# A change to a kernel

A Trainium2 kernel in raw Bass. Each change is traced through the code before it is run; then its result is given, and at the end why.

## The inputs

From the reference program:

~~~python
D_MODEL = 1024
BATCH = 1
SEQ = 512
DEPTH = 1
CHUNK = 64
QBLK = 128
N_MIXERS = 4
N_MEM = 256
ATT_HEADS = 16
ATT_HD = D_MODEL // ATT_HEADS
ML_HEADS = 4
ML_DK = D_MODEL // 2 // ML_HEADS
ML_DV = D_MODEL // ML_HEADS
GLA_HEADS = 4
GLA_DK = D_MODEL // 2 // GLA_HEADS
GLA_DV = D_MODEL // GLA_HEADS
GLA_RANK = 16
GLA_TAU = 16.0
XA_HEADS = 4
XA_HD = D_MODEL // XA_HEADS
D_FF = 2816
CONV_W = 3
DN_ALPHA = (2.0 * DEPTH) ** 0.25
DN_BETA = (8.0 * DEPTH) ** -0.25
LN_EPS = 1e-5
RMS_EPS = 1e-6
FOX_F_BIAS = 2.0
ML_F_BIAS = 3.0
SB_IN = 3 * D_MODEL
FOX_IN = 3 * D_MODEL + ATT_HEADS
ML_WIDTHS = [ML_HEADS * ML_DK, ML_HEADS * ML_DK, ML_HEADS * ML_DV, ML_HEADS * ML_DV, ML_HEADS, ML_HEADS]
GLA_WIDTHS = [GLA_HEADS * GLA_DK, GLA_HEADS * GLA_DK, GLA_HEADS * GLA_DV, GLA_HEADS * GLA_DV, GLA_RANK]
F32 = jnp.float32
HEAD_A = 64
N_HEADS_A = 8
C_A = N_HEADS_A * HEAD_A
R_DECAY = 64
R_ICLR = 64
R_VRES = 32
GN_EPS = HEAD_A * 1e-5
C_B = 512
C_C = 512
N_POOL_GROUPS = 4
def setup_inputs(seed=0):
    out = dict(first_inputs(seed))
    for name, value in second_inputs(seed + 1).items():
        if name != "x":
            out[name + "_2"] = value
    return out
def setup_inputs(seed=0):
    import zlib
    import numpy as np
    out = dict(_drawn_inputs(seed))
    spreads = {}
    factors = {'ffn_conv_b': 4.148,
     'rwkv_w_up_2': 28.766,
     'rwkv_a0_2': 4.333,
     'rwkv_k_k_2': 13.595,
     'rwkv_gn_b_2': 7.606,
     'rwkv_k_a_2': 2.693}
    for name, (base, spread) in spreads.items():
        noise = np.random.default_rng([zlib.crc32(name.encode()), seed]).standard_normal(out[name].shape)
        drawn = base * np.exp(spread * noise) if base else spread * noise
        out[name] = __import__('jax').numpy.asarray(drawn.astype(out[name].dtype))
    for name, factor in factors.items():
        out[name] = (out[name] * factor).astype(out[name].dtype)
    return out
~~~

## The kernel

This version passes the check below. Parts that the changes do not touch are left out, as marked.

~~~python
import numpy as np
from contextlib import ExitStack
import concourse.bass as bass
from concourse import mybir
F32 = mybir.dt.float32
F32R = mybir.dt.float32r
ALU = mybir.AluOpType
ACT = mybir.ActivationFunctionType
P = 128
SEQ = 512
MEM = 256
D = 1024
KB = D // P
# ... lines 14 to 16 left out
D_FF = 2816
FFB = D_FF // P
# ... lines 19 to 28 left out
UNIT = 8 * P
# ... lines 30 to 32 left out
U0, _u = {}, 0
for _name, _n in STAGE_UNITS:
    U0[_name] = _u
    _u += _n
UNITS = _u
UNITS_OF = dict(STAGE_UNITS)
DOWN_UNITS = 3
RING = 4
AHEAD = 3
EXTRA = tuple(U0["up"] + n for n in range(4)) + (U0["rwkv"] + 4, U0["rwkv"] + 5)
EXTRA_PLACES = 4
XA_KEYS = [1 + 4 * h + 2 * max(h - 1, 0) for h in range(XA_HEADS)]
# ... lines 45 to 51 stand in the diff
MV_UNITS = [[5, 7, 9, 11], [13, 14, 15, 16]]
FIRST_Q, FIRST_K = 12, 17
# ... lines 54 to 72 left out
LEVELS = [1, 2, 4, 8, 16, 32]
NL = len(LEVELS) - 1
HB = 64
CONST_WIDTHS = [("ident", P), ("mean", P), ("heads", P), ("strict", P),
                ("levels", (len(LEVELS) + 1) * HB), ("scan", SEQ)]
C0, _c = {}, 0
for _name, _n in CONST_WIDTHS:
    C0[_name] = _c
    _c += _n
CONST = _c
POOL_WINDOWS = (2, 4, 8, 16)
REGION = {0: (0, 512), 3: (512, 128), 1: (640, 384), 2: (1024, 256)}
SCORES = 1280
QUERIES = {3: (0, 512), 2: (512, 384), 0: (896, 128), 1: (1024, 256)}
QB = KB // 2
HS = SEQ // 2
PE_TILES, POOL_TILES, DVE_TILES = (1, 3, 5), (0, 2, 4), (6, 7)
OUT_PLACE = PE_TILES + POOL_TILES + DVE_TILES
def build_block(nc, w, xT, memT, vec, const, small, pool_count, outT):
    ctx = ExitStack()
    with ctx:
        def sem(name):
            return ctx.enter_context(nc.semaphore(name))
        def at(name, shape, kb, dt=F32):
            assert -2 * RING <= kb and BASE + int(kb * 1024) + 4 * int(np.prod(shape[1:])) <= nc.sbuf_usable_end, name
            return nc.alloc_sbuf_tensor_at(name, shape, dt, offset=BASE + int(kb * 1024))
        BASE = SCRATCH + 128 + 2 * RING * 1024
        w_lo = at("w_lo", [P, RING, UNIT], -2 * RING, F32R)
        stage = at("stage", [P, RING, UNIT], -2 * RING)
        w_hi = at("w_hi", [P, RING, UNIT], 2 * RING, F32R)
        H = at("H", [P, KB, SEQ], 32)
        x_hi = at("x_hi", [P, KB, SEQ], 48, F32R)
        x_lo = at("x_lo", [P, KB, SEQ], 64, F32R)
        Y = at("Y", [P, KB, SEQ], 80)
        con = at("con", [P, C0["levels"]], 96)
# ... lines 108 to 115 left out
        A0 = 115.5
# ... lines 117 to 147 left out
        soft_sum = at("soft_sum", [P, XA_HEADS, NS], A0 + 80.25)
        f_hi = at("f_hi", [P, FFB, SEQ], A0, F32R)
# ... lines 150 to 155 stand in the diff
        gcol = at("gcol", [P, 5, KB], A0 + 96)
        gmean = at("gmean", [P, 3], A0 + 96.25)
# ... lines 158 to 164 left out
        levels = at("levels", [P, len(LEVELS) + 1, HB], 26)
        scan_keep = at("scan_keep", [P, SEQ], 29.5)
# ... lines 167 to 220 left out
        s_hi = [at(f"s_hi{n}", [P, UNIT // 2], kb, F32R) for n, kb in enumerate(S_AT)]
        s_lo = [at(f"s_lo{n}", [P, UNIT // 2], kb + 2, F32R) for n, kb in enumerate(S_AT)]
        s_val = [at(f"s_val{n}", [P, UNIT // 2], kb + 2) for n, kb in enumerate(S_AT)]
        gates = at("gates", [P, 4, SEQ], A0 + 80)
        bt = at("bt", [P, 4, SEQ], 105.5)
# ... lines 226 to 231 stand in the diff
            return 4 + 2 * (j % 2) + part
        def SIG_MADE(part, j):
            return 4 * (j // 2) + 2 * part + j % 2 + 1
# ... lines 235 to 242 left out
        def V(name, j=0):
            return vcol[:, bass.ds(V0[name] + j, 1)]
        ident = C("ident")
# ... lines 246 to 260 left out
        UP_HALVES = 4
# ... lines 262 to 265 left out
        HALF = [slice(0, SEQ // 2), slice(SEQ // 2, SEQ)]
# ... lines 267 to 272 left out
        landed = [sem(f"landed{j}") for j in range(RING)]
# ... lines 274 to 278 left out
        whi_made = sem("whi_made")
        wlo_made = sem("wlo_made")
        unit_done = sem("unit_done")
        evac = sem("evac")
# ... lines 283 to 288 left out
        EV0 = {}
# ... lines 290 to 294 left out
        CREDIT = 2
# ... lines 296 to 306 left out
        BEFORE = {s: {n: sum(list(c.values())[:k]) for k, n in enumerate(c)} for s, c in EACH.items()}
# ... lines 308 to 320 left out
        h_made = sem("h_made")
# ... lines 322 to 344 left out
        ff_conv = sem("ff_conv")
        ff_tap = sem("ff_tap")
        ff_sig = sem("ff_sig")
# ... lines 348 to 353 stand in the diff
        rw_shifted_s = sem("rw_shifted")
# ... lines 355 to 367 left out
        levels_in_s = sem("levels_in")
# ... lines 369 to 421 left out
        t_made_s = sem("t_made")
        t_hi_s = sem("t_hi")
        t_lo_s = sem("t_lo")
        st_sum_s = sem("st_sum")
        st_hi_s = sem("st_hi")
        st_lo_s = sem("st_lo")
        st_done_s = sem("st_done")
        st_copy_s = sem("st_copy")
# ... lines 430 to 499 left out
        def _(pe):
            pe.sem_inc(unit_done, CREDIT)
            def product(out, u, slot, hi, lo, ready=None, blocks=8, k0=0, last_k=None, done=True, between=None):
                pe.wait_ge(wlo_made, 2 * u + 1)
                for k in range(blocks):
                    if k == 4:
                        pe.wait_ge(wlo_made, 2 * u + 2)
                    if between is not None and k in between:
                        between[k]()
                    if ready is not None:
                        pe.wait_ge(*ready(k))
                    if slot is None:
                        wh, wl = unit_hi(u)[:, k * P:(k + 1) * P], unit_lo(u)[:, k * P:(k + 1) * P]
                    else:
                        wh, wl = w_hi[:, slot, k * P:(k + 1) * P], w_lo[:, slot, k * P:(k + 1) * P]
                    first = k0 + k == 0
                    end = k0 + k == (blocks - 1 if last_k is None else last_k)
                    pe.matmul(out, wl, hi(k), start=first, stop=False)
                    pe.matmul(out, wh, lo(k), start=False, stop=False)
                    mm = pe.matmul(out, wh, hi(k), start=False, stop=end)
                if done:
                    mm.then_inc(unit_done, 1)
# ... lines 522 to 777 left out
            def xo_half(t, half, between):
                u, o = U0["xo"] + t, ps[:, XO_BANK[half][t], HALF[half]]
                for k in range(KB):
# ... lines 781 to 784 left out
                    wh, wl = unit_hi(u)[:, k * P:(k + 1) * P], unit_lo(u)[:, k * P:(k + 1) * P]
# ... lines 786 to 794 left out
                tile("xo", t, o_rows, o_rows_lo)
# ... lines 796 to 800 left out
            def halves(u0, banks, key, half, order, ahead):
# ... lines 802 to 811 left out
                for at_n, (n, k) in enumerate(order):
# ... lines 813 to 815 left out
                    if first_n[n] == at_n and not half:
                        pe.wait_ge(wlo_made, 2 * u + 1)
                    if k == 4 and not half:
                        pe.wait_ge(wlo_made, 2 * u + 2)
# ... lines 820 to 831 left out
            pe.wait_ge(evac, EV0["up"] + CREDIT)
            halves(U0["up"], range(UP_BANKS), "xo", 0, UP_FIRST,
                   {UP_FIRST.index((2, 0)): xo_y_read(9),
                    UP_FIRST.index((3, 0)): xo_y_read(10),
                    UP_FIRST.index((0, 5)): lambda: xo_sums(1, [0]),
                    UP_FIRST.index((0, 6)): lambda: xo_sums(1, [1])})
# ... lines 838 to 851 stand in the diff
                            lambda k: f_hi[:, 8 * c + k, :], lambda k: f_lo[:, 8 * c + k, :],
                            (lambda k: (ff_made, 8 * c + k + 3)) if first else None,
                            blocks=min(8, FFB - 8 * c), k0=8 * c, last_k=FFB - 1,
                            between=between if c == DOWN_UNITS - 1 else None)
            pe.wait_ge(ff_conv, UP_BANKS + 2 * FFB - 3)
            down_tile(0, U0["down"], 0, first=True)
            pe.wait_ge(ff_conv, UP_BANKS + 2 * FFB)
            pe.wait_ge(evac, EV0["down"] + CREDIT)
# ... lines 860 to 867 left out
            def joint_early():
                for at_n, src in ((MU, acc), (VAR, acc2), (GB, acc5), (GY, acc4), (ROOT2, acc3)):
                    pe.matmul(joint_place(1, at_n), C("mean"), src[:, HALF[1]], start=at_n in (MU, GB, GY), stop=False,
                              skip_group_check=True)
            def joint_late(src, table):
                for at_n, m in table:
                    pe.matmul(joint_place(1, at_n), m, src, start=False, stop=True, skip_group_check=True).then_inc(sums_done, 1)
# ... lines 875 to 880 left out
            def down_half(half):
                for c in range(DOWN_UNITS):
                    u = U0["down"] + DOWN_UNITS * (KB - 1) + c
                    for k in range(min(8, FFB - 8 * c)):
# ... lines 885 to 889 left out
                        wh, wl = unit_hi(u)[:, k * P:(k + 1) * P], unit_lo(u)[:, k * P:(k + 1) * P]
# ... lines 891 to 1216 left out
            for j in range(CA):
                for c in range(2):
                    b = U0["pool"] + 2 * j + c
                    pe.wait_ge(evac, EV0["pool"] + 2 * j + c + CREDIT - 1)
# ... lines 1221 to 1230 left out
            def x_quarter(r, c):
                return lambda k: x_hi[:, QB * r + k, HALF[c]], lambda k: x_lo[:, QB * r + k, HALF[c]]
            def t_quarter(n):
                return lambda k: t_hi[n][:, k, :], lambda k: t_lo[n][:, k, :]
            def gate_pair(p, b, i=0, first=False):
                left, right = (slice(0, UNIT // 2), slice(UNIT // 2, UNIT))
                hi0, lo0, hi1, lo1 = (t[:, (b + d) % RING, :] for d in range(2) for t in (w_hi, w_lo))
# ... lines 1238 to 1244 stand in the diff
                pe.wait_ge(wlo_made, 24 * i + (2 * b + 2))
# ... lines 1246 to 1266 stand in the diff
                    pe.wait_ge(evac, EV0["branch"] + d + CREDIT - 1)
                    product(ps[:, b % 2 if d == 0 else 1 - b % 2, :], b + d, (b + d) % RING, x_rows, x_rows_lo)
                    if d == 0:
                        mix(CA - 1)
            def step(n, m, b, i=0, opening=None):
# ... lines 1272 to 1278 left out
                pe.wait_ge(wlo_made, 24 * i + 2 * (b + 3))
                slot = (b + 2) % RING
                for d in range(2):
                    for k in range(4):
                        kk = 4 * d + k
                        wh, wl = w_hi[:, slot, kk * P:(kk + 1) * P], w_lo[:, slot, kk * P:(kk + 1) * P]
                        hi, lo = ys_hi[:, CA * n + k, :], ys_lo[:, CA * n + k, :]
# ... lines 1286 to 1301 left out
        def _(act):
            act.preload_act_table_set("sigmoid_and_others")
            act.sem_inc(evac, CREDIT)
            def split_hi(b, i=0, step=0, parts=range(2)):
                if b in EXTRA:
                    act.wait_ge(extra_in[EXTRA.index(b) % EXTRA_PLACES], 16 * (EXTRA.index(b) // EXTRA_PLACES + 1))
                else:
                    beside = len([u for u in EXTRA if u < b and u % RING == b % RING])
                    act.wait_ge(landed[b % RING], 16 * (step // RING) * i + 16 * (b // RING + 1 - beside))
                for part in parts:
                    cols = slice(part * UNIT // 2, (part + 1) * UNIT // 2)
                    act.activation(unit_hi(b)[:, cols], unit_stage(b)[:, cols], ACT.Copy).then_inc(whi_made, 1)
# ... lines 1314 to 1341 left out
            def take_mem(u, bank, at=MEM):
                act.wait_ge(unit_done, u + CREDIT + 1)
                act.activation(mem_k[:, MK_UNITS.index(u), :], ps[:, bank, at:at + MEM], ACT.Copy).then_inc(evac, 1)
# ... lines 1345 to 1374 left out
                act.activation(o_hi[:, g, :], ps[:, bank, :], ACT.Copy).then_inc(sb_ohi, 1)
# ... lines 1376 to 1383 stand in the diff
                act.activation(norm_tile(n, "sqv")[:, p, :], Y[:, k, :], ACT.Square).then_inc(sq_made, 1)
# ... lines 1385 to 1401 left out
            def scale_shift(n):
                v = KB * NORMS[n]
                with act.Fori(0, KB) as k:
                    act.wait_ge(normed, k + 1 + BEFORE["normed"][n])
                    shift = V("ln_b", v + k)
                    act.activation(x_hi[:, k, :], Y[:, k, :], ACT.Identity, bias=shift).then_inc(xhi_made, 1)
                    act.activation(H[:, k, :], Y[:, k, :], ACT.Identity, bias=shift).then_inc(h_made, 1)
# ... lines 1409 to 1459 left out
            def xo_shift(half, k):
                cols, shift = HALF[half], V("ln_b", KB * NORMS["xo"] + k)
                act.wait_ge(normed, KB * half + k + 1 + BEFORE["normed"]["xo"])
                act.activation(x_hi[:, k, cols], Y[:, k, cols], ACT.Identity, bias=shift).then_inc(xhi_made, 1)
                act.activation(H[:, k, cols], Y[:, k, cols], ACT.Identity, bias=shift).then_inc(h_made, 1)
# ... lines 1465 to 1482 left out
            for k in range(KB):
# ... lines 1484 to 1521 stand in the diff
                if k >= 2:
# ... lines 1523 to 1541 left out
            def h_made_of(half, k):
                act.wait_ge(normed, KB * half + k + 1 + BEFORE["normed"]["down"])
                act.activation(H[:, k, HALF[half]], Y[:, k, HALF[half]], ACT.Identity,
                               bias=V("ln_b", KB * NORMS["down"] + k)).then_inc(h_made, 1)
            def x_hi_of(half, k):
                act.wait_ge(x_scaled, KB * half + k + 1)
                act.activation(x_hi[:, k, HALF[half]], Y[:, k, HALF[half]], ACT.Copy).then_inc(xhi_made, 1)
# ... lines 1549 to 1761 left out
            for j in range(CA):
                act.activation(rw_L[:, j, :], rw_L[:, j, :], ACT.Identity, bias=V("gn_b", j)).then_inc(gn_act_s, 1)
# ... lines 1764 to 1775 left out
            for j in range(4, 16):
# ... lines 1777 to 1785 left out
                if j == 8:
# ... lines 1787 to 1793 stand in the diff
            act.wait_ge(cv_lo_s, CA - 1)
# ... lines 1795 to 1815 left out
            def pair_hi(u, part):
                slot, cols = u % RING, slice(part * UNIT // 2, (part + 1) * UNIT // 2)
# ... lines 1818 to 1828 stand in the diff
                g = gates[:, 2 * (m % 2) + d, :]
# ... lines 1830 to 1845 left out
                third_hi(b + 4, 1)
# ... lines 1847 to 1859 stand in the diff
                    split_hi(b + 4)
# ... lines 1861 to 1918 left out
        def _(pool):
            def split_lo(b, i=0, step=0, parts=range(2)):
                for part in parts:
                    cols = slice(part * UNIT // 2, (part + 1) * UNIT // 2)
                    pool.wait_ge(whi_made, 2 * step * i + (2 * b + part + 1))
                    pool.tensor_tensor(unit_lo(b)[:, cols], unit_stage(b)[:, cols], unit_hi(b)[:, cols].bitcast(F32),
                                       ALU.subtract).then_inc(wlo_made, 1)
# ... lines 1926 to 1932 left out
            def split_x(n):
                with pool.Fori(0, KB) as k:
                    pool.wait_ge(h_made, k + 1 + BEFORE["h_made"][n])
# ... lines 1936 to 1944 left out
            def up_x_lo(half, k):
                pool.wait_ge(h_made, KB * half + k + 1 + BEFORE["h_made"]["xo"])
                pool.wait_ge(xhi_made, KB * half + k + 1 + BEFORE["xhi_made"]["xo"])
                pool.tensor_tensor(x_lo[:, k, HALF[half]], H[:, k, HALF[half]], x_hi[:, k, HALF[half]].bitcast(F32),
                                   ALU.subtract).then_inc(x_ready, 1)
            for half in range(2):
                for k in range(KB):
# ... lines 1952 to 1974 stand in the diff
                pool.tensor_tensor(x_lo[:, k, HALF[half]], Y[:, k, HALF[half]], x_hi[:, k, HALF[half]].bitcast(F32),
# ... lines 1976 to 2069 left out
            for j in range(CA):
                for c in range(2):
                    split_lo(U0["pool"] + 2 * j + c + AHEAD)
                    if j and c == 0:
                        pool_lo(j - 1)
            def pair_lo(p, n):
                u, part, after = ((0, 0, 3), (1, 1, 1), (0, 1, 4), (1, 0, 2))[n]
# ... lines 2077 to 2083 stand in the diff
                for n in range(4):
                    pair_lo(p, n)
            for p in range(2 * QB):
# ... lines 2087 to 2110 left out
            for half in range(2):
                for n, k in enumerate(POOL_TILES):
                    pool.wait_ge(fin0_s, KB // 2 * half + k // 2 + 1)
                    pool.tensor_tensor(outs[:, half, 3 + n, :], H[:, k, HALF[half]], Y[:, k, HALF[half]], ALU.add).then_inc(fin_p, 1)
        @block.vector
        def _(dve):
# ... lines 2117 to 2367 left out
            for k in range(KB):
                xo_scale(1, k)
                if k + 3 < KB:
# ... lines 2371 to 2390 stand in the diff
            link(dve.tensor_tensor(gcol[:, 0, :], lng, lng, ALU.mult))
            link(dve.scalar_tensor_tensor(out=gcol[:, 1, :], in0=lng, scalar=-2.0, in1=lnb, op0=ALU.mult, op1=ALU.mult))
# ... lines 2393 to 2601 left out
            def conv_out(t):
                B, Cc, Uu = (cb[:, t % 2, n, :] for n in range(3))
                tap = lambda n: V("conv_w", n * CA + t)
# ... lines 2605 to 2639 left out
            def whole(n, r, c):
                link(dve.tensor_tensor(t_val[n][:], x_hi[:, QB * r:QB * r + QB, HALF[c]].bitcast(F32),
                                       x_lo[:, QB * r:QB * r + QB, HALF[c]].bitcast(F32), ALU.add))
            def t_sums():
                whole(3, 0, 0)
# ... lines 2645 to 2659 stand in the diff
            conv_out(2)
            t_lows()
# ... lines 2662 to 2664 left out
            dve.sem_inc(st_sum_s, 4)
            dve.sem_inc(st_hi_s, 3)
            dve.sem_inc(st_lo_s, 3)
            dve.sem_inc(st_done_s, 4)
            dve.sem_inc(st_copy_s, 3)
            def pool_out(j):
                B = cb[:, j % 2, :, :]
                dve.wait_ge(pl_mm_s, j + 1)
                dve.wait_ge(evac, EV0["pool"] + 2 * j + 2 + CREDIT)
# ... lines 2674 to 2676 left out
            for j in range(CA):
                src = cb[:, j % 2, 0, :]
                dve.wait_ge(evac, EV0["pool"] + 2 * j + 1 + CREDIT)
# ... lines 2680 to 2691 left out
            def pair_sums(p):
                u = U0["branch"] + 3 * p
                A11, A12, A21, A22 = (stage[:, (u + d) % RING, h * UNIT // 2:(h + 1) * UNIT // 2] for d in range(2) for h in range(2))
# ... lines 2695 to 2716 stand in the diff
                g1 = gates[:, 2 * (p % 2) + 1, :].rearrange("p (h n) -> p h n", n=HS)
                dve.wait_ge(unit_done, U0["branch"] + 3 * p + 2 + CREDIT)
                dve.tensor_tensor(g1, g1, quarter[:, 4:5, :].to_broadcast([P, 2, HS]), ALU.add).then_inc(st_out_s, 1)
            pool_out(CA - 1)
            def taken(p):
# ... lines 2722 to 2726 left out
                for d in range(2):
                    g = 2 * (m % 2) + d
                    dve.wait_ge(evac, EV0["branch"] + 2 * p + d + 1 + CREDIT)
# ... lines 2730 to 2751 left out
            def last_scale(half, i):
                two = slice(2 * i, 2 * i + 2)
# ... lines 2754 to 2756 left out
            for half in range(2):
# ... lines 2758 to 2764 left out
                two = slice(KB - 2, KB)
                dve.tensor_tensor(outs[:, half, two, :], H[:, two, HALF[half]], Y[:, two, HALF[half]], ALU.add).then_inc(fin_s, 1)
_INS = ["w", "xT", "memT", "vec", "const", "small", "pool_count"]
def lay_out(i):
# ... lines 2769 to 2776 left out
    up = in_tiles(f(i["ffn_up"])[0])
    up = np.stack([up[:FFB], up[FFB:]], 1).reshape(2 * FFB, P, UNIT)
# ... lines 2779 to 2790 left out
    first = np.zeros((UNITS_OF["sb"], P, UNIT), np.float32)
# ... lines 2792 to 2794 left out
    first[V_UNITS], first[MV_UNITS] = values, mem_values
# ... lines 2796 to 2809 left out
    const = np.concatenate([
        np.eye(P, dtype=f32), np.full((P, P), 1.0 / D, f32), (r // HD_A == c // HD_A).astype(f32),
        (r < c).astype(f32),
        *[((r % HB // b % 2 == 0) & (c[:, :HB] // b == r % HB // b + 1)).astype(f32) for b in LEVELS],
        (r % HB == c[:, :HB]).astype(f32),
        np.broadcast_to((t % CH != 0).astype(f32), (P, SEQ))], 1)
# ... lines 2816 to 2833 left out
~~~

## The check

Each version is built for the chip and then run in the instruction-level simulator with its race detector on. The run must end, and the outputs must be finite and agree with the reference within bounds. A version can fail by a data race, a semaphore race, a deadlock, NaN or inf, wrong values, a read of memory that it has not written, or a refusal by the build. The simulator fills memory that was never written with NaN and refuses most reads of bytes that still belong to an earlier tile.

## Change 1, to the kernel above

~~~diff
--- before.py
+++ after.py
@@ -45,7 +45,7 @@
 XA_VALUES = [2 + 4 * min(h + 2, XA_HEADS) + 2 * h for h in range(XA_HEADS)]
 LAG = 4
 UP_BANKS = 4
-UP_TURN = UP_BANKS * AHEAD
+UP_SEVENTHS = tuple(range(5, 20, 2))
 WIDE = KB // 2
 GROUPS = D // SEQ
 V_UNITS = [[0, 1, 2, 3], [4, 6, 8, 10]]
@@ -150,6 +150,14 @@
         f_lo = at("f_lo", [P, FFB, SEQ], A0 + 44, F32R)
         conv = at("conv", [P, 4, SEQ], 88)
         gate_t = at("gate_t", [P, 2, SEQ], 105.5)
+        UT_AT = ((24, 28), (80, 84), (A0 + 88, A0 + 92), (A0 + 40, A0 + 84))
+        ut_hi = [at(f"ut_hi{n}", [P, QB, HS], hi, F32R) for n, (hi, lo) in enumerate(UT_AT)]
+        ut_lo = [at(f"ut_lo{n}", [P, QB, HS], lo, F32R) for n, (hi, lo) in enumerate(UT_AT)]
+        ut_val = [at(f"ut_val{n}", [P, QB, HS], lo) for n, (hi, lo) in enumerate(UT_AT)]
+        US_AT = ((101.5, 103.5), (109.5, 111.5), (A0 + 96, 113.5))
+        us_hi = [at(f"us_hi{n}", [P, UNIT // 2], hi, F32R) for n, (hi, lo) in enumerate(US_AT)]
+        us_lo = [at(f"us_lo{n}", [P, UNIT // 2], lo, F32R) for n, (hi, lo) in enumerate(US_AT)]
+        us_val = [at(f"us_val{n}", [P, UNIT // 2], lo) for n, (hi, lo) in enumerate(US_AT)]
         acc3 = at("acc3", [P, SEQ], A0 + 90)
         acc4 = at("acc4", [P, SEQ], A0 + 92)
         acc5 = at("acc5", [P, SEQ], A0 + 94)
@@ -226,6 +234,17 @@
         outs = at("outs", [P, 2, KB, SEQ // 2], 48)
         ps = ctx.enter_context(nc.psum_tensor("ps", [P, 8, 512], F32))
         quarter = ps[:].rearrange("p b (q n) -> p (b q) n", n=HS)
+        UX0, UX1, UY0, UY1, UE = 9, 10, 13, 14, 15
+        SEVENTHS = len(UP_SEVENTHS)
+        flat = ps[:].rearrange("p b n -> p (b n)")
+        def up_bank(t):
+            p = t // 2
+            return 2 * (p // 2 % 2) + t % 2 if p >= UP_SEVENTHS[0] and p % 2 == 0 else t % UP_BANKS
+        def up_row(t):
+            if t // 2 in UP_SEVENTHS:
+                first = (UX0, UY0)[t % 2] * HS
+                return flat[:, first:first + SEQ]
+            return ps[:, up_bank(t), :]
         def s_place(n, p):
             return (0, 1 + p % 2, 3)[n]
         def LORA_BANK(part, j):
@@ -348,6 +367,7 @@
         ff_f = sem("ff_f")
         ff_hi = sem("ff_hi")
         ff_made = sem("ff_made")
+        us_add = sem("us_add")
         rw_cols_s = sem("rw_cols")
         rw_f_s = sem("rw_f")
         rw_kk_s = sem("rw_kk")
@@ -838,14 +858,50 @@
             halves(U0["up"], range(UP_BANKS), "xo", 1, UP_SECOND, {})
             for l in range(UP_HALVES, UP_BANKS):
                 product(ps[:, l, :], U0["up"] + l, (U0["up"] + l) % RING, x_rows, x_rows_lo)
-            def up_product(t, i=0):
-                pe.wait_ge(ff_conv, UP_TURN * i + (t + 1))
-                product(ps[:, t % UP_BANKS, :], UP_TURN * i + (U0["up"] + t), (U0["up"] + t) % RING, x_rows, x_rows_lo)
-            with pe.Fori(0, (2 * FFB - UP_BANKS) // UP_TURN) as i:
-                for t in range(UP_BANKS, UP_BANKS + UP_TURN):
-                    up_product(t, i)
-            for t in range(UP_BANKS + (2 * FFB - UP_BANKS) // UP_TURN * UP_TURN, 2 * FFB):
-                up_product(t)
+            def up_product(t):
+                pe.wait_ge(ff_conv, t + 1)
+                product(ps[:, up_bank(t), :], U0["up"] + t, (U0["up"] + t) % RING, x_rows, x_rows_lo)
+            def up_seventh(n, wh, wl, hi, lo, start=False):
+                out = quarter[:, n, :]
+                for k in range(QB):
+                    cols = slice(k * P, (k + 1) * P)
+                    pe.matmul(out, wl[:, cols], hi[:, k, :], start=start and k == 0, stop=False, skip_group_check=True)
+                    pe.matmul(out, wh[:, cols], lo[:, k, :], start=False, stop=False, skip_group_check=True)
+                    mm = pe.matmul(out, wh[:, cols], hi[:, k, :], start=False, stop=(k == QB - 1), skip_group_check=True)
+                return mm
+            def up_pair(p):
+                n, b = UP_SEVENTHS.index(p), U0["up"] + 2 * p
+                left, right = slice(0, UNIT // 2), slice(UNIT // 2, UNIT)
+                hi0, lo0, hi1, lo1 = (t[:, (b + d) % RING, :] for d in range(2) for t in (w_hi, w_lo))
+                B11, B21, B22 = ([t[:, QB * r:QB * r + QB, HALF[c]] for t in (x_hi, x_lo)] for r, c in ((0, 0), (1, 0), (1, 1)))
+                T1, T2, T3, T4 = ([ut_hi[j][:], ut_lo[j][:]] for j in range(4))
+                pe.wait_ge(ff_conv, UP_BANKS + 2 * p - 2)
+                pe.wait_ge(wlo_made, 2 * b + 1)
+                up_seventh(UX0, hi0[:, left], lo0[:, left], *B11, start=True).then_inc(st_done_s, 1)
+                if n == 0:
+                    pe.wait_ge(t_lo_s, 4)
+                pe.wait_ge(st_lo_s, 3 * n + 1)
+                up_seventh(UE, us_hi[0][:], us_lo[0][:], *T1, start=True).then_inc(st_done_s, 1)
+                pe.wait_ge(st_lo_s, 3 * n + 2)
+                pe.wait_ge(st_copy_s, 4 * n + 1)
+                up_seventh(UX1, us_hi[1][:], us_lo[1][:], *T2).then_inc(st_done_s, 1)
+                pe.wait_ge(wlo_made, 2 * b + 2)
+                up_seventh(UX0, hi0[:, right], lo0[:, right], *B21)
+                pe.wait_ge(wlo_made, 2 * b + 4)
+                pe.wait_ge(st_copy_s, 4 * n + 3)
+                up_seventh(UY0, hi1[:, left], lo1[:, left], *T3).then_inc(st_done_s, 1)
+                pe.wait_ge(st_lo_s, 3 * n + 3)
+                up_seventh(UX1, us_hi[2][:], us_lo[2][:], *B22).then_inc(unit_done, 1)
+                pe.wait_ge(st_copy_s, 4 * n + 4)
+                up_seventh(UY0, hi1[:, right], lo1[:, right], *T4).then_inc(unit_done, 1)
+            for n in (UX1, UY0):
+                pe.matmul(quarter[:, n, :], ident, con[:, 0:HS], start=True, stop=True)
+            for p in range(UP_HALVES // 2, FFB):
+                if p in UP_SEVENTHS:
+                    up_pair(p)
+                else:
+                    for t in (2 * p, 2 * p + 1):
+                        up_product(t)
             def down_tile(t, u, bank, first=False, between=None):
                 for c in range(DOWN_UNITS):
                     product(ps[:, bank, :], u + c, (u + c) % RING,
@@ -1238,7 +1294,7 @@
                 A, Dq, Cq, B = (quarter[:, n, :] for n in (1, 2, 3, 4))
                 if first:
                     pe.wait_ge(pl_out_s, CA - 1)
-                    pe.wait_ge(t_lo_s, 4)
+                    pe.wait_ge(t_lo_s, 4 + 4)
                 pe.wait_ge(st_out_s, 8 * i + (2 * p + 2))
                 pe.wait_ge(wlo_made, 24 * i + (2 * b + 1))
                 seventh(B, hi0[:, left], lo0[:, left], *x_quarter(0, 0), start=True).then_inc(st_done_s, 1)
@@ -1246,21 +1302,21 @@
                 if first:
                     pe.wait_ge(evac, EV0["branch"] + 2 + CREDIT)
                 seventh(Dq, hi1[:, right], lo1[:, right], *t_quarter(3), start=True)
-                pe.wait_ge(st_lo_s, 12 * i + (3 * p + 1))
+                pe.wait_ge(st_lo_s, 3 * SEVENTHS + 12 * i + (3 * p + 1))
                 n = s_place(0, p)
                 seventh(Cq, s_hi[n], s_lo[n], *t_quarter(0)).then_inc(st_done_s, 1)
                 pe.wait_ge(wlo_made, 24 * i + (2 * b + 3))
                 seventh(A, hi0[:, right], lo0[:, right], *x_quarter(1, 0), start=True).then_inc(unit_done, 1)
-                pe.wait_ge(st_lo_s, 12 * i + (3 * p + 2))
-                pe.wait_ge(st_copy_s, 12 * i + (3 * p + 1))
+                pe.wait_ge(st_lo_s, 3 * SEVENTHS + 12 * i + (3 * p + 2))
+                pe.wait_ge(st_copy_s, 4 * SEVENTHS + 12 * i + (3 * p + 1))
                 n = s_place(1, p)
                 seventh(B, s_hi[n], s_lo[n], *t_quarter(1)).then_inc(st_done_s, 1)
-                pe.wait_ge(st_lo_s, 12 * i + (3 * p + 3))
-                pe.wait_ge(st_copy_s, 12 * i + (3 * p + 2))
+                pe.wait_ge(st_lo_s, 3 * SEVENTHS + 12 * i + (3 * p + 3))
+                pe.wait_ge(st_copy_s, 4 * SEVENTHS + 12 * i + (3 * p + 2))
                 n = s_place(2, p)
                 seventh(Cq, s_hi[n], s_lo[n], *x_quarter(1, 1)).then_inc(st_done_s, 1)
                 pe.wait_ge(wlo_made, 24 * i + (2 * b + 4))
-                pe.wait_ge(st_copy_s, 12 * i + (3 * p + 3))
+                pe.wait_ge(st_copy_s, 4 * SEVENTHS + 12 * i + (3 * p + 3))
                 seventh(B, hi1[:, left], lo1[:, left], *t_quarter(2)).then_inc(unit_done, 1)
             def gate_units(b):
                 for d in range(2):
@@ -1376,8 +1432,6 @@
             for g in range(PAIRS):
                 pair(g)
             act.preload_act_table_set("natural_log_exp_and_others")
-            act.dma_start(levels[:], const[:, C0["levels"]:C0["scan"]].rearrange("p (l n) -> p l n", n=HB)).then_inc(levels_in_s, 16)
-            act.dma_start(scan_keep[:], const[:, C0["scan"]:CONST]).then_inc(levels_in_s, 16)
             def square_of(n, k, p):
                 act.wait_ge(y_made, k + (1 + CREDIT + BEFORE["y_made"][n]))
                 act.wait_ge(acc2_made, max(k - 1, 0) + BEFORE["acc2_made"][n])
@@ -1484,38 +1538,97 @@
                 xo_shift(1, k)
             split_hi(U0["up"] + 4)
             act.preload_act_table_set("gelu_apprx_tanh_and_others")
-            def ff_taken(t, i=0):
-                p = UP_TURN // 2 * i + t // 2
+            def ff_taken(t):
+                p = t // 2
                 act.wait_ge(ff_made, p + 1)
-                act.wait_ge(unit_done, UP_TURN * i + (U0["up"] + t + CREDIT + 1))
-                act.activation(conv[:, t % UP_BANKS, :], ps[:, t % UP_BANKS, :], ACT.Identity,
+                if p in UP_SEVENTHS and t % 2 == 0:
+                    act.wait_ge(us_add, UP_SEVENTHS.index(p) + 1)
+                else:
+                    act.wait_ge(unit_done, U0["up"] + t + CREDIT + 1)
+                act.activation(conv[:, t % UP_BANKS, :], up_row(t), ACT.Identity,
                                scale=V("ffn_conv", (4 + t % 2) * FFB + p),
                                bias=V("ffn_conv_b", (t % 2) * FFB + p)).then_inc(evac, 1)
-            def ff_gelu(t, i=0):
-                l = t % UP_BANKS
-                act.wait_ge(ff_conv, UP_TURN * i + (t + UP_BANKS))
+            def ff_gelu(p):
+                l = (2 * p + 1) % UP_BANKS
+                act.wait_ge(ff_conv, UP_BANKS + 2 * p + 1)
                 act.activation(gate_t[:, l // 2, :], conv[:, l - 1, :], ACT.Gelu_apprx_tanh).then_inc(ff_sig, 1)
-            def ff_top(t, i=0):
-                p = UP_TURN // 2 * i + t // 2
+            def ff_top(p):
                 act.wait_ge(ff_f, p + 3)
-                act.activation(f_hi[:, p, :], conv[:, t % UP_BANKS, :], ACT.Copy).then_inc(ff_hi, 1)
-            def ff_unit(t, i=0):
+                act.activation(f_hi[:, p, :], conv[:, 2 * p % UP_BANKS, :], ACT.Copy).then_inc(ff_hi, 1)
+            def ff_unit(t):
                 if t > 2:
-                    split_hi(U0["up"] + t + 2, i, UP_TURN)
-                ff_taken(t, i)
+                    split_hi(U0["up"] + t + 2)
+                ff_taken(t)
                 if t % 2:
-                    ff_gelu(t, i)
+                    ff_gelu(t // 2)
                 elif t:
-                    ff_top(t - 2, i)
-            for t in range(UP_BANKS):
+                    ff_top(t // 2 - 1)
+            def up_half_hi(t, part):
+                b = U0["up"] + t
+                cols = slice(part * UNIT // 2, (part + 1) * UNIT // 2)
+                beside = len([u for u in EXTRA if u < b and u % RING == b % RING])
+                act.wait_ge(landed[b % RING], 16 * (b // RING + 1 - beside))
+                act.activation(w_hi[:, b % RING, cols], stage[:, b % RING, cols], ACT.Copy).then_inc(whi_made, 1)
+            def up_sum_hi(p, n):
+                act.wait_ge(st_sum_s, 4 * UP_SEVENTHS.index(p) + (1, 3, 4)[n])
+                act.activation(us_hi[n][:], us_val[n][:], ACT.Copy).then_inc(st_hi_s, 1)
+            def up_copy(p, n):
+                i = UP_SEVENTHS.index(p)
+                to, of = ((UX1, UX0), (None, UE), (UY0, UX1), (UY1, UY0))[n]
+                if n == 1:
+                    act.wait_ge(ff_made, p + 1)
+                act.wait_ge(st_done_s, 4 * i + n + 1)
+                act.activation(conv[:, 2 * p % UP_BANKS, 0:HS] if n == 1 else quarter[:, to, :], quarter[:, of, :],
+                               ACT.Copy).then_inc(st_copy_s, 1)
+            def up_t_hi(n):
+                act.wait_ge(t_made_s, n + 1)
+                act.activation(ut_hi[n][:], ut_val[n][:], ACT.Copy).then_inc(t_hi_s, 1)
+            def beside_plain(p):
+                if p - 1 in UP_SEVENTHS:
+                    ff_taken(2 * p - 2)
+                    ff_taken(2 * p - 1)
+                up_half_hi(2 * p + 2, 0)
+                up_half_hi(2 * p + 2, 1)
+                up_half_hi(2 * p + 3, 1)
+                if p - 1 in UP_SEVENTHS:
+                    ff_gelu(p - 1)
+                up_sum_hi(p + 1, 0)
+                up_sum_hi(p + 1, 1)
+                act.wait_ge(st_sum_s, 4 * UP_SEVENTHS.index(p + 1) + 2)
+                up_half_hi(2 * p + 3, 0)
+                up_sum_hi(p + 1, 2)
+                ff_taken(2 * p)
+                ff_top(p - 1)
+            def beside_sevenths(p):
+                ff_taken(2 * p - 1)
+                up_half_hi(2 * p + 2, 0)
+                up_copy(p, 0)
+                up_half_hi(2 * p + 2, 1)
+                up_copy(p, 1)
+                ff_gelu(p - 1)
+                up_copy(p, 2)
+                up_half_hi(2 * p + 3, 0)
+                ff_top(p - 1)
+                up_copy(p, 3)
+                up_half_hi(2 * p + 3, 1)
+            for t in range(2 * UP_SEVENTHS[0] - 2):
                 ff_unit(t)
-            with act.Fori(0, (2 * FFB - UP_BANKS) // UP_TURN) as i:
-                for t in range(UP_BANKS, UP_BANKS + UP_TURN):
-                    ff_unit(t, i)
-            for t in range(UP_BANKS + (2 * FFB - UP_BANKS) // UP_TURN * UP_TURN, 2 * FFB):
+                if t in (5, 6):
+                    up_t_hi(2 * (t - 5))
+                    up_t_hi(2 * (t - 5) + 1)
+            for p in UP_SEVENTHS:
+                beside_plain(p - 1)
+                beside_sevenths(p)
+            last_p = UP_SEVENTHS[-1]
+            ff_taken(2 * last_p)
+            ff_taken(2 * last_p + 1)
+            ff_gelu(last_p)
+            for t in range(2 * last_p + 2, 2 * FFB):
                 ff_unit(t)
-            ff_top(2 * FFB - 2)
+            ff_top(FFB - 1)
             split_hi(U0["down"] + 2)
+            act.dma_start(levels[:], const[:, C0["levels"]:C0["scan"]].rearrange("p (l n) -> p l n", n=HB)).then_inc(levels_in_s, 16)
+            act.dma_start(scan_keep[:], const[:, C0["scan"]:CONST]).then_inc(levels_in_s, 16)
             act.preload_act_table_set("natural_log_exp_and_others")
             def down_square(k, cols, n):
                 act.wait_ge(y_made, n + 1 + CREDIT + BEFORE["y_made"]["down"])
@@ -1787,7 +1900,7 @@
                     act.dma_start(pool_n[:], pool_count).then_inc(pooln_in_s, 16)
                 if j == 13:
                     for n in range(4):
-                        act.wait_ge(t_made_s, n + 1)
+                        act.wait_ge(t_made_s, n + 5)
                         act.activation(t_hi[n][:], t_val[n][:], ACT.Copy).then_inc(t_hi_s, 1)
                 if c == 3:
                     conv_hi(t - 1)
@@ -1818,11 +1931,11 @@
                 act.wait_ge(landed[slot], 16 * (u // RING + 1 - len([v for v in EXTRA if v % RING == slot])))
                 act.activation(w_hi[:, slot, cols], stage[:, slot, cols], ACT.Copy).then_inc(whi_made, 1)
             def sum_hi(n, p):
-                act.wait_ge(st_sum_s, 4 * p + (1, 3, 4)[n])
+                act.wait_ge(st_sum_s, 4 * SEVENTHS + 4 * p + (1, 3, 4)[n])
                 at_n = s_place(n, p)
                 act.activation(s_hi[at_n][:], s_val[at_n][:], ACT.Copy).then_inc(st_hi_s, 1)
             def third_hi(u, p):
-                act.wait_ge(st_sum_s, 4 * p + 2)
+                act.wait_ge(st_sum_s, 4 * SEVENTHS + 4 * p + 2)
                 pair_hi(u, 0)
             def gate(m, p, d):
                 act.wait_ge(st_out_s, 2 * p + d + 3)
@@ -1847,13 +1960,13 @@
             def step(m, p):
                 b, g = U0["branch"] + 3 * p, 2 * (m % 2)
                 act.wait_ge(br_taken_s, 2 * p + 1)
-                act.wait_ge(st_done_s, 4 * p + 1)
+                act.wait_ge(st_done_s, 4 * SEVENTHS + 4 * p + 1)
                 act.activation(gates[:, g, 0:HS], quarter[:, 4, :], ACT.Copy).then_inc(st_copy_s, 1)
                 split_hi(b + 2)
                 act.wait_ge(br_taken_s, 2 * p + 2)
-                act.wait_ge(st_done_s, 4 * p + 2)
+                act.wait_ge(st_done_s, 4 * SEVENTHS + 4 * p + 2)
                 act.activation(gates[:, g + 1, :], ps[:, 1, :], ACT.Copy).then_inc(st_copy_s, 1)
-                act.wait_ge(st_done_s, 4 * p + 3)
+                act.wait_ge(st_done_s, 4 * SEVENTHS + 4 * p + 3)
                 act.activation(gates[:, g, HS:SEQ], quarter[:, 4, :], ACT.Copy).then_inc(st_copy_s, 1)
                 if p == 3 * QB - 1:
                     split_hi(b + 3)
@@ -1952,23 +2065,36 @@
                     up_x_lo(half, k)
             split_lo(U0["up"] + 4)
             pool.sem_inc(ff_made, 2)
-            def ff_low(p, slot):
+            def ff_low(p):
                 pool.wait_ge(ff_hi, p + 1)
-                pool.tensor_tensor(f_lo[:, p, :], conv[:, slot, :], f_hi[:, p, :].bitcast(F32),
+                pool.tensor_tensor(f_lo[:, p, :], conv[:, 2 * p % UP_BANKS, :], f_hi[:, p, :].bitcast(F32),
                                    ALU.subtract).then_inc(ff_made, 1)
-            def ff_unit(t, i=0):
+            def ff_unit(t):
                 if t and t % 2 == 0:
-                    ff_low(UP_TURN // 2 * i + t // 2 - 1, (t - 2) % UP_BANKS)
+                    ff_low(t // 2 - 1)
                 if t > 1:
-                    split_lo(U0["up"] + t + AHEAD, i, UP_TURN)
-            for t in range(UP_BANKS):
+                    split_lo(U0["up"] + t + AHEAD)
+            def up_pair_lo(p):
+                b = U0["up"] + 2 * p
+                for n, (d, part) in enumerate(((0, 0), (0, 1), (1, 1), (1, 0))):
+                    slot, cols = (b + d) % RING, slice(part * UNIT // 2, (part + 1) * UNIT // 2)
+                    pool.wait_ge(whi_made, 2 * b + n + 1)
+                    pool.tensor_tensor(w_lo[:, slot, cols], stage[:, slot, cols], w_hi[:, slot, cols].bitcast(F32),
+                                       ALU.subtract).then_inc(wlo_made, 1)
+            first_t = 2 * UP_SEVENTHS[0]
+            for t in range(first_t - 3):
                 ff_unit(t)
-            with pool.Fori(0, (2 * FFB - UP_BANKS) // UP_TURN) as i:
-                for t in range(UP_BANKS, UP_BANKS + UP_TURN):
-                    ff_unit(t, i)
-            for t in range(UP_BANKS + (2 * FFB - UP_BANKS) // UP_TURN * UP_TURN, 2 * FFB):
+            for p in UP_SEVENTHS:
+                up_pair_lo(p)
+                ff_low(p - 2)
+                split_lo(U0["up"] + 2 * p + 2)
+                ff_low(p - 1)
+                split_lo(U0["up"] + 2 * p + 3)
+            last_t = 2 * UP_SEVENTHS[-1] + 2
+            split_lo(U0["up"] + last_t + 2)
+            for t in range(last_t, 2 * FFB):
                 ff_unit(t)
-            ff_low(FFB - 1, (2 * FFB - 2) % UP_BANKS)
+            ff_low(FFB - 1)
             splits(U0["down"] + AHEAD, DOWN_UNITS * KB - AHEAD + 1)
             def x_lo_of(half, k):
                 pool.wait_ge(xhi_made, KB * half + k + 1 + BEFORE["xhi_made"]["pre"])
@@ -2077,7 +2203,7 @@
                 b = U0["branch"] + 3 * p
                 slot, cols = (b + u) % RING, slice(part * UNIT // 2, (part + 1) * UNIT // 2)
                 pool.wait_ge(whi_made, 2 * b + n + 1)
-                pool.wait_ge(st_sum_s, 4 * p + after)
+                pool.wait_ge(st_sum_s, 4 * SEVENTHS + 4 * p + after)
                 pool.tensor_tensor(w_lo[:, slot, cols], stage[:, slot, cols], w_hi[:, slot, cols].bitcast(F32),
                                    ALU.subtract).then_inc(wlo_made, 1)
             def pair_los(p):
@@ -2371,20 +2497,85 @@
                     xo_centre(1, k + 3)
             dve.sem_inc(ff_conv, UP_BANKS)
             dve.sem_inc(ff_f, 2)
-            with dve.Fori(0, FFB // 2) as i:
-                for j in range(UP_BANKS):
-                    p = 2 * i + j // 2
-                    tap = lambda c: V("ffn_conv", (2 * c + j % 2) * FFB + p)
-                    dve.wait_ge(evac, UP_BANKS * i + (EV0["up"] + j + CREDIT + 1))
-                    dve.scalar_tensor_tensor(out=conv[:, j, 1:SEQ], in0=ps[:, j, 0:SEQ - 1], scalar=tap(1),
-                                             in1=conv[:, j, 1:SEQ], op0=ALU.mult, op1=ALU.add).then_inc(ff_tap, 1)
-                    dve.wait_ge(ff_tap, UP_BANKS * i + (j + 1))
-                    dve.scalar_tensor_tensor(out=conv[:, j, 2:SEQ], in0=ps[:, j, 0:SEQ - 2], scalar=tap(0),
-                                             in1=conv[:, j, 2:SEQ], op0=ALU.mult, op1=ALU.add).then_inc(ff_conv, 1)
-                    if j % 2:
-                        dve.wait_ge(ff_conv, UP_BANKS * i + (j + 5))
-                        dve.wait_ge(ff_sig, p + 1)
-                        dve.tensor_tensor(conv[:, j - 1, :], conv[:, j, :], gate_t[:, j // 2, :], ALU.mult).then_inc(ff_f, 1)
+            def taps(t):
+                p, j, row = t // 2, t % UP_BANKS, up_row(t)
+                tap = lambda c: V("ffn_conv", (2 * c + t % 2) * FFB + p)
+                dve.wait_ge(evac, EV0["up"] + t + CREDIT + 1)
+                dve.scalar_tensor_tensor(out=conv[:, j, 1:SEQ], in0=row[:, 0:SEQ - 1], scalar=tap(1),
+                                         in1=conv[:, j, 1:SEQ], op0=ALU.mult, op1=ALU.add).then_inc(ff_tap, 1)
+                dve.wait_ge(ff_tap, t + 1)
+                dve.scalar_tensor_tensor(out=conv[:, j, 2:SEQ], in0=row[:, 0:SEQ - 2], scalar=tap(0),
+                                         in1=conv[:, j, 2:SEQ], op0=ALU.mult, op1=ALU.add).then_inc(ff_conv, 1)
+            def gated(p):
+                j = (2 * p + 1) % UP_BANKS
+                dve.wait_ge(ff_conv, UP_BANKS + 2 * p + 2)
+                dve.wait_ge(ff_sig, p + 1)
+                dve.tensor_tensor(conv[:, j - 1, :], conv[:, j, :], gate_t[:, j // 2, :], ALU.mult).then_inc(ff_f, 1)
+            def h_quarter(r, c):
+                return H[:, QB * r:QB * r + QB, HALF[c]]
+            def up_t(n):
+                if n == 0:
+                    dve.wait_ge(h_made, 2 * KB + BEFORE["h_made"]["xo"])
+                if n >= 2:
+                    dve.wait_ge(t_made_s, n - 1)
+                a, b = ((h_quarter(0, 1), h_quarter(0, 0)), (h_quarter(1, 1), ut_val[0][:]), (h_quarter(1, 1), h_quarter(0, 1)),
+                        (h_quarter(1, 0), ut_val[1][:]))[n]
+                if n == 1:
+                    dve.wait_ge(t_made_s, 1)
+                if n == 3:
+                    dve.wait_ge(t_made_s, 2)
+                dve.tensor_tensor(ut_val[n][:], a, b, ALU.subtract).then_inc(t_made_s, 1)
+            def up_t_low(n):
+                dve.wait_ge(t_hi_s, n + 1)
+                if n < 2:
+                    dve.wait_ge(t_made_s, 4)
+                dve.tensor_tensor(ut_lo[n][:], ut_val[n][:], ut_hi[n][:].bitcast(F32), ALU.subtract).then_inc(t_lo_s, 1)
+            def up_sums(p):
+                n, u = UP_SEVENTHS.index(p), U0["up"] + 2 * p
+                A11, A12, A21, A22 = (stage[:, (u + d) % RING, h * UNIT // 2:(h + 1) * UNIT // 2] for d in range(2) for h in range(2))
+                S1, S2, S4 = (us_val[j][:] for j in range(3))
+                dve.wait_ge(whi_made, 2 * u + 3)
+                if n:
+                    dve.wait_ge(unit_done, u - 2 + CREDIT)
+                dve.tensor_tensor(S1, A21, A22, ALU.add).then_inc(st_sum_s, 1)
+                dve.wait_ge(st_sum_s, 4 * n + 1)
+                dve.tensor_tensor(A21, A11, A21, ALU.subtract).then_inc(st_sum_s, 1)
+                dve.tensor_tensor(S2, S1, A11, ALU.subtract).then_inc(st_sum_s, 1)
+                dve.wait_ge(st_sum_s, 4 * n + 3)
+                dve.tensor_tensor(S4, A12, S2, ALU.subtract).then_inc(st_sum_s, 1)
+            def up_sum_low(p, j):
+                dve.wait_ge(st_hi_s, 3 * UP_SEVENTHS.index(p) + j + 1)
+                dve.tensor_tensor(us_lo[j][:], us_val[j][:], us_hi[j][:].bitcast(F32), ALU.subtract).then_inc(st_lo_s, 1)
+            def up_add(p):
+                n = UP_SEVENTHS.index(p)
+                two = quarter[:, UX1:UY1 + 1:UY1 - UX1, :]
+                dve.wait_ge(st_copy_s, 4 * n + 4)
+                dve.wait_ge(unit_done, U0["up"] + 2 * p + CREDIT + 1)
+                dve.tensor_tensor(two, two, conv[:, 2 * p % UP_BANKS, 0:HS].unsqueeze(1).to_broadcast([P, 2, HS]), ALU.add).then_inc(us_add, 1)
+            for p in range(FFB):
+                if p in UP_SEVENTHS:
+                    up_add(p)
+                taps(2 * p)
+                if p + 1 in UP_SEVENTHS:
+                    up_sum_low(p + 1, 2)
+                taps(2 * p + 1)
+                if p + 2 in UP_SEVENTHS:
+                    up_sums(p + 2)
+                gated(p)
+                if p == 1:
+                    up_t(0)
+                    up_t(1)
+                if p == 2:
+                    up_t(2)
+                    up_t(3)
+                    up_t_low(0)
+                    up_t_low(1)
+                if p + 2 in UP_SEVENTHS:
+                    up_sum_low(p + 2, 0)
+                    up_sum_low(p + 2, 1)
+                if p == 3:
+                    up_t_low(2)
+                    up_t_low(3)
             dve.wait_ge(ff_f, FFB + 2)
             lng = vcol[:, V0["ln_g"] + KB * NORMS["down"]:V0["ln_g"] + KB * (NORMS["down"] + 1)]
             lnb = vcol[:, V0["ln_b"] + KB * NORMS["down"]:V0["ln_b"] + KB * (NORMS["down"] + 1)]
@@ -2645,15 +2836,15 @@
                 whole(2, 0, 1)
                 whole(1, 1, 1)
                 dve.tensor_tensor(t_val[0][:], t_val[2][:], t_val[3][:], ALU.subtract).then_inc(t_made_s, 1)
-                dve.wait_ge(t_made_s, 1)
+                dve.wait_ge(t_made_s, 4 + 1)
                 whole(3, 1, 0)
                 link(dve.tensor_tensor(t_val[2][:], t_val[1][:], t_val[2][:], ALU.subtract))
                 dve.tensor_tensor(t_val[1][:], t_val[1][:], t_val[0][:], ALU.subtract).then_inc(t_made_s, 2)
-                dve.wait_ge(t_made_s, 3)
+                dve.wait_ge(t_made_s, 4 + 3)
                 dve.tensor_tensor(t_val[3][:], t_val[3][:], t_val[1][:], ALU.subtract).then_inc(t_made_s, 1)
             def t_lows():
                 for n in range(4):
-                    dve.wait_ge(t_hi_s, n + 1)
+                    dve.wait_ge(t_hi_s, n + 5)
                     dve.tensor_tensor(t_lo[n][:], t_val[n][:], t_hi[n][:].bitcast(F32), ALU.subtract).then_inc(t_lo_s, 1)
             conv_out(1)
             t_sums()
@@ -2695,22 +2886,22 @@
                 S1, S2, S4 = (s_val[s_place(n, p)][:] for n in range(3))
                 dve.wait_ge(whi_made, 2 * u + 2)
                 if p:
-                    dve.wait_ge(st_done_s, 4 * (p - 1) + 4)
+                    dve.wait_ge(st_done_s, 4 * SEVENTHS + 4 * (p - 1) + 4)
                 dve.tensor_tensor(S1, A21, A22, ALU.add).then_inc(st_sum_s, 1)
-                dve.wait_ge(st_sum_s, 4 * p + 1)
+                dve.wait_ge(st_sum_s, 4 * SEVENTHS + 4 * p + 1)
                 dve.tensor_tensor(A21, A11, A21, ALU.subtract).then_inc(st_sum_s, 1)
                 dve.tensor_tensor(S2, S1, A11, ALU.subtract).then_inc(st_sum_s, 1)
-                dve.wait_ge(st_sum_s, 4 * p + 3)
+                dve.wait_ge(st_sum_s, 4 * SEVENTHS + 4 * p + 3)
                 dve.tensor_tensor(S4, A12, S2, ALU.subtract).then_inc(st_sum_s, 1)
             def pair_sum_los(p):
                 for n in range(3):
                     at_n = s_place(n, p)
-                    dve.wait_ge(st_hi_s, 3 * p + n + 1)
+                    dve.wait_ge(st_hi_s, 3 * SEVENTHS + 3 * p + n + 1)
                     dve.tensor_tensor(s_lo[at_n][:], s_val[at_n][:], s_hi[at_n][:].bitcast(F32), ALU.subtract).then_inc(st_lo_s, 1)
             def gate_out(p):
                 g = 2 * (p % 2)
-                dve.wait_ge(st_done_s, 4 * p + 4)
-                dve.wait_ge(st_copy_s, 3 * p + 3)
+                dve.wait_ge(st_done_s, 4 * SEVENTHS + 4 * p + 4)
+                dve.wait_ge(st_copy_s, 4 * SEVENTHS + 3 * p + 3)
                 g0 = gates[:, g, :].rearrange("p (h n) -> p h n", n=HS)
                 dve.tensor_tensor(g0, g0, quarter[:, 1:4:2, :], ALU.add).then_inc(st_out_s, 1)
             def gate_out2(p):
~~~

### Trace

1. The hunks, in order.
- Constants: `UP_TURN` goes, `UP_SEVENTHS = tuple(range(5, 20, 2))` comes (5, 7, ..., 19, eight pairs).
- Tensors: `ut_hi/ut_lo/ut_val` (4 KiB each) at 24/28, 80/84, A0+88/92, A0+40/84. `us_hi/us_lo/us_val` (2 KiB each) at 101.5/103.5, 109.5/111.5, A0+96/113.5.
- PSUM: quarters UX0=9, UX1=10, UY0=13, UY1=14, UE=15 (banks 4 to 7), plus `up_bank` and `up_row`.
- Semaphore `us_add`.
- PE: the Fori is replaced by `up_pair` or `up_product` per pair. Branch waits shift by 3 or 4 times SEVENTHS, and `t_lo_s` by 4.
- ACT: the `levels` and `scan_keep` DMAs move after the up stage. New `up_half_hi`, `up_sum_hi`, `up_copy`, `up_t_hi`, `beside_plain` and `beside_sevenths`. `t_made_s` waits shift by 4.
- Pool: `up_pair_lo` and the unrolled loops, and shifted branch waits.
- DVE: `taps`, `gated`, `up_t`, `up_t_low`, `up_sums`, `up_sum_low` and `up_add`, and shifted waits.

2. Places. `ut_hi[0]` and `ut_lo[0]` cover 24 to 32, over `levels` (26 to 29.5) and `scan_keep` (29.5 to 31.5). Could the DMA land on live data? It now follows `ff_top(FFB - 1)`, which waits `ff_f` 24. That needs the taps of t=43, and so PE's last up product. Closed by that wait.
`ut_hi[3]` covers f_hi tiles 20 and 21. Tile 20 is written by `ff_top(20)` in `ff_unit(42)`, after `ff_taken(42)` waits for unit 42, which PE issues after pair 19. f_lo follows through `ff_hi`. Closed likewise. `us_hi[2]` ends at 213.5 KiB above BASE. SCRATCH is not printed, so the total cannot be formed.

3. `ut_val[1]` at 84 covers part of `Y`. `up_t(0)` waits `h_made` for 16 xo steps. The ACT reads of Y, `x_hi` and then `H`, are issued before that last increment, and the Trainium skill states a strict FIFO for ScalarE. The conversions of T on ACT come after `ff_unit(5)` and `ff_unit(6)`; DVE supplies T1 and T2 after `gated(1)`, and T3 and T4 after `gated(2)`. `gated(2)` needs `ff_gelu(2)`, done in `ff_unit(5)`. No cycle there.

4. Counts. Each `up_pair` gives `st_done_s` 4 (UX0, UE, UX1, UY0) and `unit_done` 2. `up_sums` gives `st_sum_s` 4, `up_sum_hi` and `up_sum_low` 3 each, `up_copy` 4. Eight pairs give 32, 24 and 32, which are the shifts used in the branch stage. For pair 7, `up_sums` waits `unit_done, u - 2 + CREDIT` with u = U0+14, so U0+12+CREDIT: exactly the level after pair 5's units 10 and 11. Agrees.

5. PSUM. UX0 lies in bank 4, UX1 in 5, UY0 in 6, UY1 and UE in 7. Do the accumulations without start, onto ACT's copies, add? The two `ident` matmuls with start set the written bits of quarters 10 and 13, and no later start falls in banks 5 or 6 during this loop. ACT writes leave the bits alone, per the Trainium skill's PSUM page, so they add. Copy 0 reads bank 4 before PE's second UX0 group, because PE waits `st_copy_s` 4n+1 first. Earlier users of banks 4 to 7 stand in lines left out.

6. The weights. `w_lo` and `stage` are both allocated at -2*RING with [P, RING, UNIT]: the same 16 KiB. A low half therefore overwrites its raw half in place. `up_sums(5)`, with u = U0+10, reads A11 and A12 (unit 10, left and right) and A21 and A22 (unit 11) from `stage`. It starts after `whi_made` 2u+3.
ACT's order in `beside_plain(4)` is `up_half_hi(10,0)`, `(10,1)`, `(11,1)`, giving counts 2u+1, 2u+2, 2u+3. Then come `up_sum_hi(5,0)`, `up_sum_hi(5,1)`, a wait for `st_sum_s` 2, and `up_half_hi(11,0)` giving 2u+4. So the hi of the replaced A21 is ordered.

7. Does Pool keep A11, A12 and A22 until DVE has read them? `up_pair_lo` loops over (0,0), (0,1), (1,1), (1,0) with only `pool.wait_ge(whi_made, 2 * b + n + 1)`. For pair 5 the first write, `w_lo[:, slot, left]` of unit 10, is A11's bytes and may start at 2b+1. DVE reads A11 in `tensor_tensor(A21, A11, A21, ...)` and in `S2 = S1 - A11`, after 2b+3. The second write, at 2b+2, is A12, which DVE reads in S4, its last sum. The third, at 2b+3, is A22, which S1 reads after that very same count.
The branch stage's `pair_lo` has `pool.wait_ge(st_sum_s, ... + after)` with after 3, 4, 1, 2. `up_pair_lo` has no such line.

8. Could an earlier wait on Pool supply the order? Before `up_pair_lo(5)` Pool runs `ff_unit(0)` to `ff_unit(6)`. The last waits are `ff_hi` 3 in `ff_low(2)` and the `whi_made` of unit 9. None follows pair 5's sums. `up_sums(5)` sits in DVE's p=3 trip after `taps(7)`, while `ff_hi` 3 needs only `gated(2)`. In later pairs the preceding Pool waits are `ff_low(p - 1)` of the previous trip, that is `ff_hi` p-2, and a `whi_made`; neither waits on `st_sum_s` for the new pair.
Could `whi_made` 2b+4 help? It follows `st_sum_s` 2, and in fact the ACT `up_sum_hi(p, 1)` before it waits for 3. That protects only the fourth write, (1,0). The first three stay open.

9. Is the reverse order, Pool before DVE, forced? DVE waits on `whi_made` from ACT and never on `wlo_made` here. Nothing orders the two engines. If Pool runs first, which the earlier threshold makes likely, S2 and S4 are built from remainders instead of weights, so the values would be wrong as well.

10. Does the run reach this point? ACT finishes `ff_unit(7)` and then converts units 10 and 11. DVE reaches `up_sums(5)` after `taps(7)`, which needs only `ff_taken(7)`. `st_sum_s` then releases ACT. No block is seen before the conflict; the weight DMAs are in lines left out.

11. Weighing. Space and unseen bank users cannot be settled from the printed lines. The unordered Pool write of `w_lo` against DVE reads of `stage`, at pair 5, is present on every schedule and is the first fault met. Wrong sums would be its consequence. The forecast is a data race.

Verdict before the run: it fails with a data race (chance of passing: 4 in 100).

### Result

The version failed with a data race.

~~~text
RaceCondition: Single-core race (core 0)
READ(stage_50) without proper synchronization with prior op WRITE(w_lo_49) which is Pool instruction #190, but this READ is only synchronized with Pool instructions through #184.
Prior Instruction I-12190 :  PL TensorTensor wait:S[whi_made]>=149 out=[dt.float32r@w_lo_49_set+2048:[[4096, 128], [1, 512]]] in=[dt.float32@stage_50_set+2048:[[4096, 128], [1, 512]], dt.float32@w_hi_51_set+2048:[[4096, 128], [1, 512]]] op=AluOpType.subtract  update:S[wlo_made]++1
Current Instruction I-13747 : DVE TensorTensor wait:S[st_sum]>=1 out=[dt.float32@stage_50_set+3072:[[4096, 128], [1, 512]]] in=[dt.float32@stage_50_set+2048:[[4096, 128], [1, 512]], dt.float32@stage_50_set+3072:[[4096, 128], [1, 512]]] op=AluOpType.subtract  update:S[st_sum]++1
  F
~~~

## Trying a fix

Step 7 found this. `whi_made` 149 is `2 * b + 1` with b = 74: Pool's first `w_lo` write, at +2048, is A11; the DVE subtract at `st_sum` 1 reads it. Repair: per-half waits on `st_sum_s`, as in `pair_lo`, which already has them.

~~~diff
--- before.py
+++ after.py
@@ -2077,7 +2077,8 @@
             def up_pair_lo(p):
                 b = U0["up"] + 2 * p
-                for n, (d, part) in enumerate(((0, 0), (0, 1), (1, 1), (1, 0))):
+                for n, (d, part, after) in enumerate(((0, 0, 3), (0, 1, 4), (1, 1, 1), (1, 0, 2))):
                     slot, cols = (b + d) % RING, slice(part * UNIT // 2, (part + 1) * UNIT // 2)
                     pool.wait_ge(whi_made, 2 * b + n + 1)
+                    pool.wait_ge(st_sum_s, 4 * UP_SEVENTHS.index(p) + after)
                     pool.tensor_tensor(w_lo[:, slot, cols], stage[:, slot, cols], w_hi[:, slot, cols].bitcast(F32),
                                        ALU.subtract).then_inc(wlo_made, 1)
~~~

A11 now waits for the third sum, A12 for the fourth, and A22 and the replaced A21 for the first and second, so each raw half has had its last DVE read. The sums of a pair need three ACT conversions and an earlier pair's `unit_done`, nothing that Pool does later, so no cycle appears. Left-out users of banks 5 and 6, of the reused places and of the shifted counts could hide a second fault; a pass is likelier. Chance of passing: 76 in 100.

The patched version passed the check.

The run confirms the cause and forecast, for the simulator; the patched version was not run on a chip. The patch cures the fault: A11 and A12 follow their last raw reads. After the wait for four, the last two `st_sum_s` waits add no order, as the count never falls here. Of a pair's four low halves only A11's can still run beside one of its sums, the fourth. One wait for four before the loop would also do, holding A11 longer.

## Why change 1 failed

An in-place low half must be ordered after the last read of the raw half, on whichever engine that reader runs. The rule follows from the shared allocation; the Trainium skill's overview calls unsynchronised concurrent access to one memory a real hazard. Before the change the up stage took no sums from `stage`, so `split_lo`'s wait on ACT's count sufficed. On a chip the sums could take remainders for weights (not run).

The trace in hindsight. The forecast was right. Steps 6 and 7 decided it: the shared bytes, then the missing `st_sum_s` wait beside the branch stage's `pair_lo`. Recounting steps 4, 6 and 8 gives the same numbers. A false detail is step 2's "`levels` (26 to 29.5)". Seven rows of 64 float32 are 1792 bytes, so it ends at 27.75; the closing wait is unaffected. Step 7's "3, 4, 1, 2" is out of order for `pair_lo`, whose tuple gives 3, 1, 4, 2; the value for each half is the same, and the patched version uses step 7's order because its own loop takes the halves so. In the failing run Pool's write came before the DVE read, so no Pool wait held it back, as step 8 found. The message's #184 concerns the other direction, step 9's: the DVE read was ordered after Pool's instructions only through #184, and the write is #190. Steps 2, 5 and 10 left SCRATCH, bank users and weight DMAs to left-out lines; the patched version passed without a change to any of them.

To carry over. When a split writes its low part over the raw operand and another engine also reads that operand, check that each overwrite is ordered after every reader's completion. The order may come from a wait on the reader's own count, as in `pair_lo`, or through a high part's count that itself follows the reads, as for step 8's fourth write. A high part's count that does not follow the reads is not enough.
